# A change to a kernel

A Trainium2 kernel in raw Bass. Each change is traced through the code before it is run; then its result is given, and at the end why.

## The inputs

From the reference program:

~~~python
D_MODEL = 1024
BATCH = 1
SEQ = 1024
DEPTH = 1
MIX_WIDTH = D_MODEL
ATTN_HEAD_DIM = 64
ATTN_WIDTH = MIX_WIDTH // 2
ATTN_HEADS = ATTN_WIDTH // ATTN_HEAD_DIM
ATTN_KV_HEADS = ATTN_HEADS // 4
ATTN_KV_WIDTH = ATTN_KV_HEADS * ATTN_HEAD_DIM
WINDOW = 128
ATTN_BLOCK = 128
HGRN_KEY_DIM = 128
HGRN_WIDTH = MIX_WIDTH - ATTN_WIDTH
HGRN_HEADS = HGRN_WIDTH // HGRN_KEY_DIM
HGRN_VAL_DIM = HGRN_WIDTH // HGRN_HEADS
HGRN_KEY_WIDTH = HGRN_HEADS * HGRN_KEY_DIM
CHUNK = 64
IN_SPLITS = (ATTN_WIDTH, ATTN_KV_WIDTH, ATTN_KV_WIDTH, HGRN_KEY_WIDTH, HGRN_KEY_WIDTH, HGRN_WIDTH, HGRN_WIDTH)
IN_COLS = sum(IN_SPLITS)
IN_OFFSETS = tuple(int(s) for s in np.cumsum(IN_SPLITS)[:-1])
D_FF = ((8 * D_MODEL) // 3 + 255) // 256 * 256
CONV_WIDTH = 3
N_MOD = 6
EPS = 1e-6
POOL_WIDTH = D_MODEL // 2
POOL_WINDOWS = (2, 4, 8, 16)
N_POOL_GROUPS = len(POOL_WINDOWS)
POOL_GROUP_DIM = POOL_WIDTH // N_POOL_GROUPS
DIFF_HEAD_DIM = 64
N_DIFF_HEADS = D_MODEL // (4 * DIFF_HEAD_DIM)
def setup_inputs(seed=0):
    out = dict(first_inputs(seed))
    for name, value in second_inputs(seed + 1).items():
        if name != "x":
            out[name + "_2"] = value
    return out
def setup_inputs(seed=0):
    import zlib
    import numpy as np
    out = dict(_drawn_inputs(seed))
    spreads = {}
    factors = {'mix_norm_g': 3.098,
     'attn_sinks': 64.0,
     'attn_out_g': 9.968,
     'hgrn_lb_logits': 6.619,
     'hgrn_out_g': 5.482,
     'ffn_norm_g': 3.048,
     'conv_b': 8.0,
     'lam_q1_2': 5.934,
     'lam_k1_2': 5.034,
     'lam_q2_2': 64.0,
     'lam_k2_2': 64.0}
    for name, (base, spread) in spreads.items():
        noise = np.random.default_rng([zlib.crc32(name.encode()), seed]).standard_normal(out[name].shape)
        drawn = base * np.exp(spread * noise) if base else spread * noise
        out[name] = jnp.asarray(drawn.astype(out[name].dtype))
    for name, factor in factors.items():
        out[name] = (out[name] * factor).astype(out[name].dtype)
    return out
~~~

## The kernel

This version passes the check below. Parts that the changes do not touch are left out, as marked.

~~~python
import numpy as np
import concourse.bass as bass
from concourse import mybir
from concourse.alu_op_type import AluOpType as ALU
F32 = mybir.dt.float32
F32R = mybir.dt.float32r
U32 = mybir.dt.uint32
ACT = mybir.ActivationFunctionType
AX = mybir.AxisListType
P = 128
D = 1024
T = 1024
KD = D // P
NB = T // P
HALF = 512
FF = 2816
# ... lines 17 to 19 left out
HEADS = 4
DH = 64
WINDOWS = (2, 4, 8, 16)
LEVELS = 7
NEG = -1e30
FAR = 1e32
F_TINY = 2.0 ** -63
SLOPE_STEP = 2.0 ** (-8.0 / HEADS)
# ... lines 28 to 37 stand in the diff
                      ("hgrn_g", 4), ("ffn_g", 8), ("cw0", FT), ("cw1", FT), ("cw2", FT), ("cb", FT), ("final_g", 8),
                      ("pool_scale", 4), ("subln", 1), ("pre_g", 8), ("post_g", 8), ("fpre_g", 8), ("fpost_g", 8)):
# ... lines 40 to 42 left out
C_IDENT, C_AMASK, C_LMASK, C_DIST = 0, 128, 384, 384 + LEVELS * 64
C_CNT = C_DIST + T
NCONST = C_CNT + 4 * 16
U_IN, U_OUT = 0, IN_TILES
# ... lines 47 to 56 left out
def build(nc, wstream, x_t, ada, cols_d, const_d, sinks_d, lams_d, pool_mix, x_spill, out, upto=99):
    base = 16512
    K = 1024
# ... lines 60 to 62 left out
    w_hi = [at(f"w_hi{s}", [P, 1024], F32R, 8 * K + 4 * K * s) for s in range(2)]
    w_lo = [at(f"w_lo{s}", [P, 1024], F32R, 16 * K + 4 * K * s) for s in range(2)]
# ... lines 65 to 70 left out
    const = small("const", NCONST)
    cols = small("cols", NCOLS)
    sinks = small("sinks", 8)
    lams = small("lams", 256)
    ones = small("ones", 1)
# ... lines 76 to 80 left out
    lb = small("lb", 4)
    one_minus_lb = small("one_minus_lb", 4)
    subln8 = small("subln8", 1)
    neg_lam = small("neg_lam", 1)
    lam_s = small("lam_s", 4)
# ... lines 86 to 91 left out
    at_max = small("at_max", 8)
    at_neg = small("at_neg", 8)
    at_es = small("at_es", 8)
    at_sum = small("at_sum", 8)
    at_rec = small("at_rec", 8)
    at_ssq = small("at_ssq", 8)
    at_rms = small("at_rms", 8)
    at_rinv = small("at_rinv", 8)
# ... lines 100 to 109 left out
    h_hi = at("h_hi", [P, KD, T], F32R, A0)
    h_lo = at("h_lo", [P, KD, T], F32R, A0 + 32 * K)
    ada_first = at("ada_first", [P, ADA_FIRST, KD, ADA_CHUNK], F32, A0)
    hb = at("hb", [P, 16, T], F32, A0)
    XW0 = A0 + 64 * K
    xw = at("xw", [P, 26, T], F32, XW0)
    x = xw[:, 0:KD, :]
    W0 = XW0 + 32 * K
    def wk(name, shape, dtype, kib):
# ... lines 119 to 126 stand in the diff
    y_acc = wk("y_acc", [P, KD, T], F32, 4)
    conv_u = wk("conv_u", [P, T], F32, 32)
# ... lines 129 to 153 left out
    ps = [nc.alloc_psum_tensor(f"ps{s}", [P, T], F32) for s in range(4)]
    ident = const[:, C_IDENT:C_IDENT + P]
    def col(name, n=0, w=1):
        return cols[:, COLS[name][0] + n:COLS[name][0] + n + w]
    def colv(name):
        return cols[:, COLS[name][0]:COLS[name][0] + COLS[name][1]].rearrange("p (n a) -> p n a", a=1)
    def half(t, h):
        return t[:, h * HALF:(h + 1) * HALF]
    def sem(name):
        return nc.alloc_semaphore(name)
    class Chain:
# ... lines 165 to 168 left out
        def step(self, ins):
            ins.then_inc(self.s, 1)
            self.n += 1
        def wait(self, back=0):
            self.eng.wait_ge(self.s, self.value() - back if back else self.value())
        def enter(self, i, per):
            self.base, self.n, self.i, self.per = self.base + self.n, 0, i, per
        def leave(self, trips):
            assert self.n == self.per, (self.n, self.per)
            self.base, self.n, self.i = self.base + self.per * trips, 0, None
# ... lines 179 to 185 stand in the diff
    ada_rest_ready, ada_rest_acc, ada_rest_sum, mod_rest = (sem("ada_rest_ready"), sem("ada_rest_acc"),
                                                            sem("ada_rest_sum"), sem("mod_rest"))
    sq_ready, sq_added, stat_ready, rms_ready, rinv_ready, rb_ready = (
# ... lines 189 to 194 stand in the diff
    hg_vs, hg_vt, hg_v, hg_kt, hg_ktok, hg_kv, hg_ss, hg_s, hg_cp, hg_o, hg_oc, hg_sq = (
        sem(n) for n in ("hg_vs", "hg_vt", "hg_v", "hg_kt", "hg_ktok", "hg_kv", "hg_ss", "hg_s", "hg_cp", "hg_o",
                         "hg_oc", "hg_sq"))
    hg_sum, hg_root, hg_on, hg_ot, hg_done = (sem(n) for n in ("hg_sum", "hg_root", "hg_on", "hg_ot", "hg_done"))
# ... lines 199 to 205 stand in the diff
    ffn = [{n: sem(f"ffn{b}_{n}") for n in ("conv0", "conv", "silu", "act", "hi", "act_ready", "dn_full",
                                            "dn_free")} for b in (1, 2)]
    fin_x = sem("fin_x")
    spilled = sem("spilled")
    pl_free, pl_w, pl_pooled, pl_mixed, pl_hi, pl_ready = (
        sem(n) for n in ("pl_free", "pl_w", "pl_pooled", "pl_mixed", "pl_hi", "pl_ready"))
# ... lines 212 to 215 left out
        sem(n) for n in ("vd_t", "vd_ready", "df_qs", "df_s", "df_m", "df_ex", "df_a", "df_t", "df_atr",
                         "df_pv", "df_oc"))
# ... lines 218 to 221 left out
        sem(n) for n in ("o2_free", "x_back2", "post_scaled", "post_added"))
    lam_ready, lam_exp = sem("lam_ready"), sem("lam_exp")
    lam_loaded, sinks_loaded = sem("lam_loaded"), sem("sinks_loaded")
# ... lines 225 to 230 left out
    def _(sp):
        def load_unit(u, s, first=False):
            if not first:
                sp.wait_ge(w_split, 2 * u - 2)
# ... lines 235 to 247 stand in the diff
                load_unit(2 * i + s, s)
            load_ada(i)
        with sp.Fori(ADA_REST, UPTO.get(upto, UNITS) // 2) as i:
            for s in range(2):
                load_unit(2 * i + s, s)
    @block.gpsimd
# ... lines 254 to 259 stand in the diff
            if not first:
                pool.wait_ge(unit_done, u - 1)
            pool.tensor_tensor(w_hi[s][:, :], raw[s][:, :], ones[:, :].broadcast_to([P, 1024]),
                               ALU.mult).then_inc(w_split, 1)
# ... lines 264 to 272 left out
    def _(pe):
        def unit_tile(ps_out, s, nk, off, hi, lo, first_k=0, start=True, stop=True):
            for k in range(nk):
# ... lines 276 to 281 left out
                for h in range(2):
                    sl = slice(h * HALF, (h + 1) * HALF)
                    mm = pe.matmul(ps_out[:, sl], w_lo[s][:, wsl], hi[:, first_k + k, sl], start=False, stop=z)
            return mm
        def gemm_pair(i, u0, hi, lo, free):
            for s in range(2):
                pe.wait_ge(w_split, 2 * (2 * i + (u0 + s)) + 2)
# ... lines 289 to 301 stand in the diff
        def branch(u0, hi, lo, full, free):
            with pe.Fori(0, 2) as i:
                for s in range(2):
                    pe.wait_ge(w_split, 2 * (2 * i + (u0 + s)) + 2)
# ... lines 306 to 308 left out
        def norm(n):
            pe.wait_ge(sq_added, KD * (n + 1))
            for j in range(NB):
                mm = pe.matmul(ps[3][:, j:j + 1], sq_sum[:, j * P:(j + 1) * P], ones[:, :], start=True, stop=True)
            mm.then_inc(stat_ready, 1)
            pe.wait_ge(rinv_ready, n + 1)
            for j in range(NB):
                mm = pe.matmul(ps[2][:, j * P:(j + 1) * P], rinv[:, j:j + 1].broadcast_to([P, P]), ident,
                               start=True, stop=True)
            mm.then_inc(rb_ready, 1)
        def transposes(dst, src, n=NB):
            for j in range(n):
# ... lines 321 to 347 stand in the diff
            pe.wait_ge(hg_vs, h + 1)
            pe.wait_ge(hg_sq, h + 1)
# ... lines 350 to 384 left out
        for h in range(HEADS):
            pe.wait_ge(hg_on, h + 1)
            pe.wait_ge(hg_done, h - 1) if h >= 2 else None
# ... lines 388 to 442 stand in the diff
        first_pair(U_OUT, h_hi, h_lo, mixed_ready, 0)
        gemm(KD, U_OUT, h_hi, h_lo, out_free, first=1)
# ... lines 445 to 479 left out
        gemm(4, U_POOL, h_hi, h_lo, pl_free, first=1)
# ... lines 481 to 497 left out
        def diff_scores(h, i):
# ... lines 499 to 502 left out
            for c in range(2):
                rows = slice(DH * c, DH * (c + 1))
                for k0 in range(0, nk, HALF):
                    k1 = min(nk, k0 + HALF)
                    mm = pe.matmul(ps[c][:, k0:k1], df_q[rows, i % 2, :], df_k[rows, k0:k1], start=True, stop=True)
# ... lines 508 to 523 stand in the diff
            gate_half(h, 0)
# ... lines 525 to 547 left out
        first_pair(U_OUT2, h_hi, h_lo, mx_ready, 0, dst=(ps[2], ps[3]))
        gemm(KD, U_OUT2, h_hi, h_lo, o2_free, first=1)
# ... lines 550 to 556 left out
    def _(act):
        chain = Chain(act, act_chain)
        def norm(n, src, ready):
            for k in range(KD):
                ready(k)
                if k >= 2:
                    act.wait_ge(sq_added, KD * n + k - 1)
                act.activation(sq[k % 2][:, :], src[:, k, :], ACT.Square).then_inc(sq_ready, 1)
            act.wait_ge(stat_ready, n + 1)
            act.activation(rms[:, :], ps[3][:, 0:NB], ACT.Sqrt, bias=eps[:, :], scale=1.0 / D).then_inc(rms_ready, 1)
        def norm_split(m, shift=None):
            for k in range(KD):
# ... lines 569 to 601 stand in the diff
        k_e, k_tok, q_e, v_tok, v_stage = (hb[:, n, :] for n in (6, 7, 8, 9, 13))
        act.sem_inc(hg_sq, 1)
        with act.Fori(0, HEADS) as h:
            act.activation(v_stage, xw[:, T_I + h, :], ACT.Copy).then_inc(hg_vs, 1)
# ... lines 606 to 621 left out
            act.activation(d_s[0], ps[0][:, :], ACT.Square).then_inc(hg_oc, 1)
            act.activation(xw[:, T_I + h, :], ps[0][:, :], ACT.Copy).then_inc(hg_sq, 1)
        act.wait_ge(hg_sum, HEADS)
# ... lines 625 to 654 stand in the diff
        act.wait_ge(at_out, HEADS)
        act.dma_start(x, x_t).then_inc(x_back, 16)
        for k in range(KD):
            act.activation(h_hi[:, k, :], xw[:, T_G + k, :], ACT.Copy).then_inc(mixed_hi, 1)
# ... lines 659 to 713 left out
        for base_t, sc, dst in ((0, DH ** -0.5, qo), (4, 1.0, df_kv[:, :, 0, :]), (8, 1.0, vt)):
# ... lines 715 to 781 left out
    def _(dve):
        chain = Chain(dve, dve_chain)
# ... lines 784 to 790 left out
        def norm(n, added=KD - 1):
            for k in range(added, KD):
                add_square(n, k)
            dve.wait_ge(rms_ready, n + 1)
            dve.reciprocal(rinv[:, :], rms[:, :]).then_inc(rinv_ready, 1)
            dve.wait_ge(rb_ready, n + 1)
        def norm_split(m, src, gain, shift=None):
# ... lines 798 to 805 left out
            for k in range(KD):
                if k >= 2:
                    low(k - 2)
                    dve.wait_ge(h_ready, KD * m + k - 1)
                dve.scalar_tensor_tensor(sq[k % 2][:, :], src[:, k, :], gain(k), ps[2][:, :], ALU.mult,
# ... lines 811 to 829 stand in the diff
                for hh in range(2):
                    sl = slice(hh * w, (hh + 1) * w)
                    if k == 0:
                        ins = dve.tensor_scalar(dst[:, sl], src[:, k, sl], cond[:, 0:1], None, ALU.mult)
                    else:
                        chain.wait(1)
                        ins = dve.scalar_tensor_tensor(dst[:, sl], src[:, k, sl], cond[:, k:k + 1], dst[:, sl],
                                                       ALU.mult, ALU.add)
                    if inc is not None and k == KD - 1 and hh == 1:
# ... lines 839 to 873 stand in the diff
        chain.step(dve.memset(resets.rearrange("p (c t) -> p c t", c=NB)[:, :, 0:1], 0.0))
        chain.wait()
        dve.wait_ge(hg_act, 1)
        for h in range(HEADS):
            dve.tensor_scalar(xw[:, T_F + h, :], xw[:, T_F + h, :], one_minus_lb[:, h:h + 1], lb[:, h:h + 1],
# ... lines 879 to 884 stand in the diff
        lmask = const[:, C_LMASK:C_LMASK + LEVELS * 64].bitcast(U32).rearrange("p (l t) -> p l t", l=LEVELS)
        def copy_scores(h, lv):
            dve.wait_ge(const_ready, 16)
# ... lines 888 to 966 left out
        hg_gate(2)
# ... lines 968 to 1028 stand in the diff
            dve.wait_ge(mixed_hi, k + 1)
            dve.tensor_tensor(h_lo[:, k, :], xw[:, T_G + k, :], h_hi[:, k, :].bitcast(F32),
                              ALU.subtract).then_inc(mixed_ready, 1)
# ... lines 1032 to 1133 left out
        bias = const[:, C_DIST:C_DIST + T]
# ... lines 1135 to 1174 left out
        for first, gate in ((0, gate_a), (HEADS // 2, gate_b_tile)):
# ... lines 1176 to 1229 left out
        norm(4, added=0)
        dve.wait_ge(x_back2, 16)
        post(0, y2, "post_g", post_t, squares=5)
        norm(5, added=KD - 2)
# ... lines 1234 to 1261 left out
def up_units(w):
    k, n = w.shape
    return w.reshape(k // P, P, n // P, P).transpose(2, 1, 0, 3).reshape(n // P, P, k)
# ... lines 1265 to 1267 left out
def ffn_units(first, second, down):
    a, b = up_units(first), up_units(second)
    d = down.reshape(FG, 2, P, 2, 4, P).transpose(0, 3, 2, 4, 1, 5).reshape(FT, P, D)
    order = [a[0], b[0], a[1], b[1]]
    for i in range(1, FG):
        order += [a[2 * i], b[2 * i], d[2 * i - 2], d[2 * i - 1], a[2 * i + 1], b[2 * i + 1]]
    return np.stack(order + [d[FT - 2], d[FT - 1]])
def kernel(**inputs):
# ... lines 1276 to 1278 left out
    heads = np.arange(D // 2).reshape(2, HEADS, DH).transpose(1, 0, 2).reshape(-1)
    w_in, b_in = v["w_in"][0], v["b_in"][0]
# ... lines 1281 to 1291 stand in the diff
    assert wstream.shape == (UNITS, P, D)
    cw = v["conv_w"][0]
# ... lines 1294 to 1319 left out
~~~

## The check

Each version is built for the chip and then run in the instruction-level simulator with its race detector on. The run must end, and the outputs must be finite and agree with the reference within bounds. A version can fail by a data race, a semaphore race, a deadlock, NaN or inf, wrong values, a read of memory that it has not written, or a refusal by the build. The simulator fills memory that was never written with NaN and refuses most reads of bytes that still belong to an earlier tile. The race detector takes semaphore waits and drains, with what follows from them, as order. Queue order serves between TensorE's matmuls and transposes, except in the row-tile case below; on another engine it does not order a compute instruction's write after an earlier compute instruction's read, whatever the distance. It also counts as data races, when nothing orders them, two engines on one PSUM bank and 32-partition quadrant, reads included; two matmuls from different row tiles of one tiling mode into one bank and quadrant; and two Pool instructions in which different Q7 cores both read or both write the same 16 partitions, the cores being counted from each operand's start partition. A wait on an engine's compute instruction covers its earlier compute instructions. Most reads of SBUF or PSUM bytes last written under another tensor's name are refused, padding included.

## Change 1, to the kernel above

~~~diff
--- before.py
+++ after.py
@@ -28,10 +28,12 @@
 LAMBDA_INIT = 0.2
 T_F, T_Q, T_I, T_G, T_QA, T_KA, T_VA = 0, 4, 8, 12, 16, 20, 21
 IN_TILES = 22
+ATTN_UNITS = 6
 M_SHIFT, M_SCALE, M_GATE, M_SHIFT_F, M_SCALE_F, M_GATE_F = (8 * n for n in range(6))
 ADA_CHUNK = 512
 ADA_FIRST = 4
 ADA_REST = 8
+ADA_BLOCKS = ADA_REST - 3
 COLS = {}
 _n = 0
 for _name, _width in (("c", 8), ("ada_b", 48), ("mix_g", 8), ("b_in", 22), ("attn_g", 4), ("lb0", 4), ("lb1", 4),
@@ -119,8 +121,13 @@
         return at(name, shape, dtype, W0 + int(kib * K))
     def xk(name, shape, dtype, kib):
         return at(name, shape, dtype, XW0 + int(kib * K))
-    ada_rest = wk("ada_rest", [P, KD, ADA_CHUNK], F32, 56)
-    ada_acc = wk("ada_acc", [P, ADA_CHUNK], F32, 72)
+    ada_rest = xk("ada_rest", [P, KD, ADA_CHUNK], F32, 4 * T_G)
+    at_p = [xk(f"at_p{j}", [P, T], F32, 88 + 4 * j) for j in range(2)]
+    at_pt_s = [xk("at_pt0", [P, T], F32, 96), xw[:, T_VA, :]]
+    va_tok = xk("va_tok", [P, NB, P], F32, 100)
+    at_qs = xk("at_qs", [P, HALF], F32, 104)
+    at_ks = xk("at_ks", [P, 256], F32, 106)
+    at_scr = xk("at_scr", [P, NB, HALF], F32, 88)
     ada_acc4 = wk("ada_acc4", [P, ADA_FIRST, ADA_CHUNK], F32, 4)
     sq = [wk(f"sq{s}", [P, T], F32, 64 + 4 * s) for s in range(2)]
     sq_sum = wk("sq_sum", [P, T], F32, 0)
@@ -179,7 +186,8 @@
     raw_ready = [sem(f"raw_ready{s}") for s in range(2)]
     w_split = sem("w_split")
     unit_done = sem("unit_done")
-    cols_ready, const_ready, x_ready = sem("cols_ready"), sem("const_ready"), sem("x_ready")
+    cols_ready, const_ready = sem("cols_ready"), sem("const_ready")
+    x_ready = [sem(f"x_ready{j}") for j in range(2)]
     ada_first_ready = [sem(f"ada_first_ready{j}") for j in range(ADA_FIRST)]
     cond_ready, ones_ready, eps_ready = sem("cond_ready"), sem("ones_ready"), sem("eps_ready")
     ada_first_acc, ada_first_sum, mod_first = sem("ada_first_acc"), sem("ada_first_sum"), sem("mod_first")
@@ -189,6 +197,7 @@
         sem("sq_ready"), sem("sq_added"), sem("stat_ready"), sem("rms_ready"), sem("rinv_ready"), sem("rb_ready"))
     nrm_scaled, nrm_hi, h_ready = sem("nrm_scaled"), sem("nrm_hi"), sem("h_ready")
     in_free = sem("in_free")
+    fill_full, fill_used = sem("fill_full"), sem("fill_used")
     f_ready, g_ready, hg_act = sem("f_ready"), sem("g_ready"), sem("hg_act")
     hg_zero, hg_k, hg_b, hg_d, hg_qe, hg_e, hg_qem, hg_kem, hg_p = (
         sem(n) for n in ("hg_zero", "hg_k", "hg_b", "hg_d", "hg_qe", "hg_e", "hg_qem", "hg_kem", "hg_p"))
@@ -199,7 +208,7 @@
     va_t, va_ready = sem("va_t"), sem("va_ready")
     at_q, at_s, at_m, at_e, at_t, at_pt, at_o, at_done = (
         sem(n) for n in ("at_q", "at_s", "at_m", "at_e", "at_t", "at_pt", "at_o", "at_done"))
-    at_sumsq, at_root, at_on, at_ot, at_out = (sem(n) for n in ("at_sumsq", "at_root", "at_on", "at_ot", "at_out"))
+    at_root, at_inv, at_on, at_ot, at_out = (sem(n) for n in ("at_root", "at_inv", "at_on", "at_ot", "at_out"))
     mixed_hi, mixed_ready = sem("mixed_hi"), sem("mixed_ready")
     x_back = sem("x_back")
     out_free = sem("out_free")
@@ -235,13 +244,15 @@
             sp.dma_start(raw[s][:, :], wstream[u, :, :]).then_inc(raw_ready[s], 16)
         def load_ada(j, first=False):
             if not first:
-                sp.wait_ge(ada_rest_acc, j)
+                sp.wait_ge(ada_rest_sum, j)
             sp.dma_start(ada_rest[:, :, :], ada[ADA_FIRST + j, :, :, :]).then_inc(ada_rest_ready, 16)
         sp.dma_start(cols[:, :], cols_d).then_inc(cols_ready, 16)
-        sp.dma_start(x, x_t).then_inc(x_ready, 16)
-        for s in range(2):
-            load_unit(s, s, first=True)
-        sp.wait_ge(h_ready, KD)
+        for j in range(2):
+            sp.dma_start(x[:, 4 * j:4 * j + 4, :], x_t[:, 4 * j:4 * j + 4, :]).then_inc(x_ready[j], 16)
+        for j in range(ADA_FIRST):
+            sp.dma_start(ada_first[:, j, :, :], ada[j, :, :, :]).then_inc(ada_first_ready[j], 16)
+            if j % 2:
+                load_unit(j // 2, j // 2, first=True)
         load_ada(0, first=True)
         with sp.Fori(1, ADA_REST) as i:
             for s in range(2):
@@ -254,6 +265,13 @@
     def _(pool):
         pool.memset(ones[:, :], 1.0).then_inc(ones_ready, 1)
         pool.memset(eps[:, :], EPS).then_inc(eps_ready, 1)
+        for k in range(KD):
+            pool.wait_ge(sq_ready, k + 1)
+            if k == 0:
+                pool.tensor_copy(sq_sum[:, :], sq[0][:, :]).then_inc(sq_added, 1)
+            else:
+                pool.wait_ge(sq_added, k)
+                pool.tensor_tensor(sq_sum[:, :], sq_sum[:, :], sq[k % 2][:, :], ALU.add).then_inc(sq_added, 1)
         pool.wait_ge(ones_ready, 1)
         def split(u, s, i, first=False):
             pool.wait_ge(raw_ready[s], 16 * i + 16)
@@ -289,13 +307,27 @@
                 pe.wait_ge(free, 2 * i + (s + 1))
                 unit_tile(ps[s], s, KD, 0, hi, lo).then_inc(unit_done, 1)
         def first_pair(u0, hi, lo, ready, count, dst=(ps[0], ps[1])):
-            pe.wait_ge(w_split, 2 * u0 + 4)
-            for k in range(KD):
-                pe.wait_ge(ready, count + k + 1)
-                for s in range(2):
+            lead = 2
+            pe.wait_ge(w_split, 2 * u0 + 2)
+            for n in range(KD + lead):
+                for s, k in ((0, n), (1, n - lead)):
+                    if not 0 <= k < KD:
+                        continue
+                    if s == 0:
+                        pe.wait_ge(ready, count + k + 1)
+                    elif k == 0:
+                        pe.wait_ge(w_split, 2 * u0 + 4)
                     mm = unit_tile(dst[s], s, 1, k * P, hi, lo, first_k=k, start=(k == 0), stop=(k == KD - 1))
                     if k == KD - 1:
                         mm.then_inc(unit_done, 1)
+        def unit_half(dst, s, hf, hi, lo):
+            sl = slice(hf * HALF, (hf + 1) * HALF)
+            for k in range(KD):
+                wsl = slice(k * P, (k + 1) * P)
+                pe.matmul(dst, w_hi[s][:, wsl], hi[:, k, sl], start=(k == 0), stop=False)
+                pe.matmul(dst, w_hi[s][:, wsl], lo[:, k, sl], start=False, stop=False)
+                mm = pe.matmul(dst, w_lo[s][:, wsl], hi[:, k, sl], start=False, stop=(k == KD - 1))
+            return mm
         def gemm(units, u0, hi, lo, free, first=0):
             with pe.Fori(first, units // 2) as i:
                 gemm_pair(i, u0, hi, lo, free)
@@ -321,27 +353,89 @@
                 mm = pe.transpose(dst[:, j * P:(j + 1) * P], src[:, j * P:(j + 1) * P], ident)
             return mm
         pe.wait_ge(ones_ready, 1)
+        pe.wait_ge(const_ready, 16)
+        norm(0)
         pe.wait_ge(ada_first_acc, 1)
         for j in range(16):
             mm = pe.matmul(ps[3][:, 16 + j:17 + j], ada_acc4[:, j // 4, (j % 4) * P:(j % 4 + 1) * P], ones[:, :],
                            start=True, stop=True)
         mm.then_inc(ada_first_sum, 1)
-        pe.wait_ge(const_ready, 16)
-        norm(0)
+        def ada_chunk(j):
+            pe.wait_ge(ada_rest_acc, j + 1)
+            for n in range(4):
+                mm = pe.matmul(ps[3][:, HALF + n:HALF + n + 1], ada_rest[:, 0, n * P:(n + 1) * P], ones[:, :],
+                               start=True, stop=True)
+            mm.then_inc(ada_rest_sum, 1)
         pe.wait_ge(mod_first, 1)
         first_pair(U_IN, h_hi, h_lo, h_ready, 0)
-        with pe.Fori(1, ADA_REST + 1) as i:
+        ada_chunk(0)
+        with pe.Fori(1, ATTN_UNITS // 2) as i:
             gemm_pair(i, U_IN, h_hi, h_lo, in_free)
-            pe.wait_ge(ada_rest_acc, i)
-            for j in range(4):
-                mm = pe.matmul(ps[3][:, j:j + 1], ada_acc[:, j * P:(j + 1) * P], ones[:, :], start=True, stop=True)
-            mm.then_inc(ada_rest_sum, 1)
-        with pe.Fori(ADA_REST + 1, IN_TILES // 2) as i:
-            gemm_pair(i, U_IN, h_hi, h_lo, in_free)
+            ada_chunk(i)
+        pe.wait_ge(in_free, 2 + 1)
+        transposes(ps[2], xw[:, T_VA, :]).then_inc(va_t, 1)
+        def fill(n, f):
+            if f % 2 == 0:
+                pe.wait_ge(w_split, 4 * n + (2 * (U_IN + ATTN_UNITS + f // 2) + 2))
+            pe.wait_ge(fill_used, 4 * n + (f + 1))
+            mm = unit_half(half(ps[3], 1), f // 2, f % 2, h_hi, h_lo)
+            mm.then_inc(unit_done if f % 2 else fill_full, 1)
+        def window(n, first=False, with_ada=False):
+            kcs = (1,) if first else (0, 1)
+            def turn(j):
+                pe.wait_ge(at_e, 2 * n + (j + 1))
+                pe.wait_ge(at_pt, 2 * n + (j + 1))
+                for kc in kcs:
+                    for g in range(HEADS):
+                        mm = pe.transpose(ps[2][:, (kc * HEADS + g) * P:(kc * HEADS + g + 1) * P],
+                                          at_p[j][:, g * 256 + kc * P:g * 256 + (kc + 1) * P], ident)
+                mm.then_inc(at_t, 1)
+            def values(j):
+                pe.wait_ge(at_pt, 2 * n + (j + 2))
+                if not (first and j == 0):
+                    pe.wait_ge(at_done, 2 * n + j)
+                for g in range(HEADS):
+                    for kc in kcs:
+                        rhs = (va_tok[:, 0, DH * j:DH * (j + 1)] if first
+                               else va_tok[:, n + (kc - 1), DH * j:DH * (j + 1)])
+                        mm = pe.matmul(ps[3][:, j * 256 + g * DH:j * 256 + (g + 1) * DH],
+                                       at_pt_s[j][:, (kc * HEADS + g) * P:(kc * HEADS + g + 1) * P], rhs,
+                                       start=(kc == kcs[0]), stop=(kc == 1))
+                mm.then_inc(at_o, 1)
+            pe.wait_ge(at_q, n + 1)
+            for j in range(2):
+                rows = slice(DH * j, DH * (j + 1))
+                for g in range(HEADS):
+                    if first:
+                        mm = pe.matmul(ps[j][:, g * 256 + P:(g + 1) * 256], at_qs[rows, g * P:(g + 1) * P],
+                                       xw[rows, T_KA, 0:P], start=True, stop=True)
+                    else:
+                        mm = pe.matmul(ps[j][:, g * 256:(g + 1) * 256], at_qs[rows, g * P:(g + 1) * P],
+                                       at_ks[rows, :], start=True, stop=True)
+                mm.then_inc(at_s, 1)
+            if with_ada:
+                pe.wait_ge(mod_rest, n + 3)
+            fill(n, 0)
+            fill(n, 1)
+            turn(0)
+            fill(n, 2)
+            values(0)
+            turn(1)
+            fill(n, 3)
+            values(1)
+            if with_ada:
+                pe.wait_ge(fill_used, 4 * n + 5)
+                ada_chunk(n + 3)
+        window(0, first=True, with_ada=True)
+        with pe.Fori(1, ADA_BLOCKS) as n:
+            window(n, with_ada=True)
+        pe.wait_ge(mod_rest, ADA_REST)
+        with pe.Fori(ADA_BLOCKS, NB) as n:
+            window(n)
         if upto < 2:
             return
-        pe.wait_ge(in_free, IN_TILES + 2)
-        pe.wait_ge(mod_rest, ADA_REST)
+        pe.wait_ge(at_done, 2 * NB)
+        pe.wait_ge(fill_used, 4 * NB + 1)
         k_f, b_c, d_s, p_s = hb[:, 0, :], hb[:, 1, :], (hb[:, 2, :], hb[:, 3, :]), (hb[:, 4, :], hb[:, 5, :])
         k_e, k_tok, q_e, v_tok, s_t, state, v_stage = (hb[:, n, :] for n in (6, 7, 8, 9, 10, 11, 13))
         with pe.Fori(0, HEADS) as h:
@@ -388,55 +482,11 @@
             transposes(ps[h % 2], hb[:, h % 2, :]).then_inc(hg_ot, 1)
         if upto < 3:
             return
-        pe.wait_ge(hg_done, HEADS)
-        transposes(ps[0], xw[:, T_VA, :]).then_inc(va_t, 1)
-        pe.wait_ge(va_ready, 1)
-        q_s, k_s, p_t = hb[:, 4, 0:HALF], hb[:, 4, HALF:HALF + 256], [hb[:, 7 + j, :] for j in range(2)]
-        at_p = [hb[:, 5 + j, :] for j in range(2)]
-        va_tok = hb[:, 3, :].rearrange("p (n f) -> p n f", n=NB)
-        def window(n, first=False):
-            kcs = (1,) if first else (0, 1)
-            pe.wait_ge(at_q, n + 1)
-            pe.wait_ge(va_ready, 1)
-            for j in range(2):
-                for g in range(HEADS):
-                    rows = slice(DH * j, DH * (j + 1))
-                    if first:
-                        mm = pe.matmul(ps[j][:, g * 256 + P:(g + 1) * 256], q_s[rows, g * P:(g + 1) * P],
-                                       xw[rows, T_KA, 0:P], start=True, stop=True)
-                    else:
-                        mm = pe.matmul(ps[j][:, g * 256:(g + 1) * 256], q_s[rows, g * P:(g + 1) * P],
-                                       k_s[rows, :], start=True, stop=True)
-                mm.then_inc(at_s, 1)
-            for j in range(2):
-                pe.wait_ge(at_e, 2 * n + (j + 1))
-                if not (first and j == 0):
-                    pe.wait_ge(at_pt, 2 * n + j)
-                for kc in kcs:
-                    for g in range(HEADS):
-                        mm = pe.transpose(ps[2][:, (kc * HEADS + g) * P:(kc * HEADS + g + 1) * P],
-                                          at_p[j][:, g * 256 + kc * P:g * 256 + (kc + 1) * P], ident)
-                mm.then_inc(at_t, 1)
-                pe.wait_ge(at_pt, 2 * n + (j + 1))
-                if not first:
-                    pe.wait_ge(at_done, 2 * n + (j - 1))
-                for g in range(HEADS):
-                    for kc in kcs:
-                        rhs = (va_tok[:, 0, DH * j:DH * (j + 1)] if first
-                               else va_tok[:, n + (kc - 1), DH * j:DH * (j + 1)])
-                        mm = pe.matmul(ps[3][:, j * HALF + g * DH:j * HALF + (g + 1) * DH],
-                                       p_t[j][:, (kc * HEADS + g) * P:(kc * HEADS + g + 1) * P], rhs,
-                                       start=(kc == kcs[0]), stop=(kc == 1))
-                mm.then_inc(at_o, 1)
-        window(0, first=True)
-        with pe.Fori(1, NB) as n:
-            window(n)
-        at_oall = hb[:, 9:13, :].rearrange("p a n -> p (a n)").rearrange("p (n g f) -> p n g f", n=NB, g=HEADS)
         pe.wait_ge(at_on, 1)
         for g in range(HEADS):
             pe.wait_ge(at_out, g - 1) if g >= 2 else None
             for n in range(NB):
-                mm = pe.transpose(ps[g % 2][:, n * P:(n + 1) * P], at_oall[:, n, g, :], ident)
+                mm = pe.transpose(ps[2 + g % 2][:, n * P:(n + 1) * P], xw[:, T_QA + g, n * P:(n + 1) * P], ident)
             mm.then_inc(at_ot, 1)
         if upto < 4:
             return
@@ -508,16 +558,10 @@
             mm.then_inc(df_s, 1)
         def gate_half(h, i):
             s, hf = i // 2 % 2, i % 2
-            sl = slice(hf * HALF, (hf + 1) * HALF)
-            dst = half(ps[3], 1)
             if hf == 0:
                 pe.wait_ge(w_split, 8 * h + (2 * (U_GATE + i // 2) + 2))
             pe.wait_ge(gate_tanh, NB * h + (i + 1))
-            for k in range(KD):
-                wsl = slice(k * P, (k + 1) * P)
-                pe.matmul(dst, w_hi[s][:, wsl], h_hi[:, k, sl], start=(k == 0), stop=False)
-                pe.matmul(dst, w_hi[s][:, wsl], h_lo[:, k, sl], start=False, stop=False)
-                mm = pe.matmul(dst, w_lo[s][:, wsl], h_hi[:, k, sl], start=False, stop=(k == KD - 1))
+            mm = unit_half(half(ps[3], 1), s, hf, h_hi, h_lo)
             mm.then_inc(unit_done if hf else gate_full, 1)
         with pe.Fori(0, HEADS) as h:
             diff_scores(h, 0)
@@ -569,33 +613,73 @@
                 act.wait_ge(nrm_scaled, KD * m + k + 1)
                 act.activation(h_hi[:, k, :], sq[k % 2][:, :], ACT.Identity,
                                bias=(mod[:, shift + k:shift + k + 1] if shift is not None else 0.0)).then_inc(nrm_hi, 1)
-        for j in range(ADA_FIRST):
-            act.dma_start(ada_first[:, j, :, :], ada[j, :, :, :]).then_inc(ada_first_ready[j], 16)
         act.dma_start(const[:, :], const_d).then_inc(const_ready, 16)
         act.dma_start(sinks[:, :], sinks_d.partition_broadcast(P)).then_inc(sinks_loaded, 16)
         act.dma_start(lams[:, :], lams_d.partition_broadcast(P)).then_inc(lam_loaded, 16)
         act.wait_ge(cols_ready, 16)
         act.activation(cond[:, :], col("c", 0, 8), ACT.Silu).then_inc(cond_ready, 1)
+        act.wait_ge(eps_ready, 1)
+        norm(0, x, lambda k: act.wait_ge(x_ready[k // 4], 16))
+        act.wait_ge(mod_first, 1)
+        norm_split(0, M_SHIFT)
         act.wait_ge(lam_ready, 1)
         act.activation(lb[:, :], one_minus_lb[:, :], ACT.Sigmoid).then_inc(lam_exp, 1)
         act.activation(lam_s[:, 2:4], lam_s[:, 0:2], ACT.Exp).then_inc(lam_exp, 1)
-        act.wait_ge(eps_ready, 1)
-        norm(0, x, lambda k: act.wait_ge(x_ready, 16))
-        act.wait_ge(mod_first, 1)
-        norm_split(0, M_SHIFT)
         act.sem_inc(in_free, 2)
-        with act.Fori(0, IN_TILES // 2) as i:
+        for s, t in enumerate((T_VA, T_KA)):
+            act.wait_ge(unit_done, U_IN + s + 1)
+            act.activation(xw[:, t, :], ps[s][:, :], ACT.Identity, bias=col("b_in", t)).then_inc(in_free, 1)
+        with act.Fori(1, ATTN_UNITS // 2) as i:
             for s in range(2):
                 act.wait_ge(unit_done, 2 * i + (U_IN + s + 1))
                 act.wait_ge(cols_ready, 16)
-                act.activation(xw[:, 2 * i + s, :], ps[s][:, :], ACT.Identity,
-                               bias=colv("b_in")[:, 2 * i + s, :]).then_inc(in_free, 1)
-        if upto < 2:
-            return
-        act.wait_ge(in_free, IN_TILES + 2)
+                act.activation(xw[:, 2 * i + (T_QA + s - 2), :], ps[s][:, :], ACT.Identity,
+                               bias=colv("b_in")[:, 2 * i + (T_QA + s - 2), :]).then_inc(in_free, 1)
+        act.wait_ge(va_t, 1)
+        act.activation(va_tok[:, :, :], ps[2][:, :].rearrange("p (n f) -> p n f", n=NB), ACT.Copy).then_inc(at_pt, 1)
+        act.sem_inc(fill_used, 1)
+        def window(n, first=False):
+            lo = P if first else 0
+            def exps(j):
+                act.wait_ge(at_m, 2 * n + (j + 1))
+                for g in range(HEADS):
+                    part = at_p[j][:, g * 256 + lo:(g + 1) * 256]
+                    act.activation(part, part, ACT.Exp, bias=at_neg[:, 4 * j + g:4 * j + g + 1],
+                                   accum_out=at_sum[:, 4 * j + g:4 * j + g + 1])
+                act.activation(at_es[:, 4 * j:4 * j + 4], at_es[:, 4 * j:4 * j + 4], ACT.Exp).then_inc(at_e, 1)
+            def turned(j):
+                act.wait_ge(at_t, 2 * n + (j + 1))
+                act.activation(at_pt_s[j][:, 4 * lo:], ps[2][:, 4 * lo:], ACT.Copy).then_inc(at_pt, 1)
+            def filled(f):
+                s, hf = f // 2, f % 2
+                if hf:
+                    act.wait_ge(unit_done, 2 * n + (U_IN + ATTN_UNITS + s + 1))
+                else:
+                    act.wait_ge(fill_full, 2 * n + (s + 1))
+                act.wait_ge(cols_ready, 16)
+                act.activation(xw[:, 2 * n + s, hf * HALF:(hf + 1) * HALF], half(ps[3], 1), ACT.Identity,
+                               bias=colv("b_in")[:, 2 * n + s, :]).then_inc(fill_used, 1)
+            exps(0)
+            filled(0)
+            exps(1)
+            filled(1)
+            turned(0)
+            filled(2)
+            turned(1)
+            filled(3)
+        window(0, first=True)
+        with act.Fori(1, ADA_BLOCKS) as n:
+            window(n)
+        act.wait_ge(fill_used, 4 * ADA_BLOCKS + 1)
         act.activation(xw[:, T_F:T_F + 4, :], xw[:, T_F:T_F + 4, :], ACT.Sigmoid).then_inc(hg_act, 1)
         act.activation(xw[:, T_Q:T_Q + 4, :], xw[:, T_Q:T_Q + 4, :], ACT.Silu).then_inc(hg_act, 1)
+        with act.Fori(ADA_BLOCKS, NB) as n:
+            window(n)
+        if upto < 2:
+            return
+        act.wait_ge(fill_used, 4 * NB + 1)
         act.activation(xw[:, T_G:T_G + 4, :], xw[:, T_G:T_G + 4, :], ACT.Silu).then_inc(hg_act, 1)
+        act.wait_ge(at_done, 2 * NB)
         act.wait_ge(f_ready, 2 * HEADS)
         act.activation(xw[:, 22:26, :], xw[:, 22:26, :], ACT.Ln).then_inc(g_ready, 1)
         b_c, d_s, p_s = hb[:, 1, :], (hb[:, 2, :], hb[:, 3, :]), (hb[:, 4, :], hb[:, 5, :])
@@ -625,30 +709,22 @@
         act.activation(hg_rms[:, :], hg_ssq[:, :], ACT.Sqrt, bias=eps[:, :], scale=1.0 / P).then_inc(hg_root, 1)
         if upto < 3:
             return
-        va_stage = hb[:, 3, :]
-        act.wait_ge(va_t, 1)
-        act.activation(va_stage, ps[0][:, :], ACT.Copy).then_inc(va_ready, 1)
-        at_p = [hb[:, 5 + j, :] for j in range(2)]
-        p_t = [hb[:, 7 + j, :] for j in range(2)]
-        def window(n, first=False):
-            lo = P if first else 0
-            for j in range(2):
-                act.wait_ge(at_m, 2 * n + (j + 1))
-                for g in range(HEADS):
-                    part = at_p[j][:, g * 256 + lo:(g + 1) * 256]
-                    act.activation(part, part, ACT.Exp, bias=at_neg[:, 4 * j + g:4 * j + g + 1],
-                                   accum_out=at_sum[:, 4 * j + g:4 * j + g + 1])
-                act.activation(at_es[:, 4 * j:4 * j + 4], at_es[:, 4 * j:4 * j + 4], ACT.Exp).then_inc(at_e, 1)
-                act.wait_ge(at_t, 2 * n + (j + 1))
-                act.activation(p_t[j][:, 4 * lo:], ps[2][:, 4 * lo:], ACT.Copy).then_inc(at_pt, 1)
-        window(0, first=True)
-        with act.Fori(1, NB) as n:
-            window(n)
-        act.wait_ge(at_sumsq, NB)
+        act.wait_ge(hg_d, 8 * HEADS)
+        act.wait_ge(at_done, 2 * NB)
+        o_blocks = xw[:, T_QA:T_QA + 4, :].rearrange("p g (n f) -> p n g f", n=NB)
+        for n in range(NB):
+            ins = act.activation(at_scr[:, n, :].rearrange("p (g f) -> p g f", g=HEADS), o_blocks[:, n, :, :], ACT.Square,
+                                 accum_out=at_ssq[:, n:n + 1])
+        ins.then_inc(at_root, 1)
+        act.wait_ge(at_root, 1)
         act.activation(at_rms[:, :], at_ssq[:, :], ACT.Sqrt, bias=eps[:, :], scale=1.0 / (4 * P)).then_inc(at_root, 1)
+        act.wait_ge(at_inv, 1)
+        for n in range(NB):
+            ins = act.activation(o_blocks[:, n, :, :], o_blocks[:, n, :, :], ACT.Copy, scale=at_rinv[:, n:n + 1])
+        ins.then_inc(at_on, 1)
         for g in range(HEADS):
             act.wait_ge(at_ot, g + 1)
-            act.activation(xw[:, T_QA + g, :], ps[g % 2][:, :], ACT.Copy, scale=col("attn_g", g)).then_inc(at_out, 1)
+            act.activation(xw[:, T_QA + g, :], ps[2 + g % 2][:, :], ACT.Copy, scale=col("attn_g", g)).then_inc(at_out, 1)
         if upto < 4:
             return
         act.wait_ge(hg_done, HEADS)
@@ -811,19 +887,6 @@
                                          ALU.mult).then_inc(nrm_scaled, 1)
             low(KD - 2)
             low(KD - 1)
-        dve.wait_ge(cols_ready, 16)
-        dve.wait_ge(lam_loaded, 16)
-        chain.step(dve.tensor_tensor(one_minus_lb[:, :], col("lb0", 0, 4), col("lb1", 0, 4), ALU.subtract))
-        chain.step(dve.tensor_tensor_reduce(lams[:, 0:64], lams[:, 0:64], lams[:, 64:128], 1.0, 0.0, ALU.mult,
-                                            ALU.add, lam_s[:, 0:1]))
-        dve.tensor_tensor_reduce(lams[:, 128:192], lams[:, 128:192], lams[:, 192:256], 1.0, 0.0, ALU.mult,
-                                 ALU.add, lam_s[:, 1:2]).then_inc(lam_ready, 1)
-        dve.wait_ge(lam_exp, 2)
-        chain.step(dve.tensor_scalar(one_minus_lb[:, :], lb[:, :], -1.0, 1.0, ALU.mult, ALU.add))
-        chain.step(dve.tensor_tensor(neg_lam[:, :], lam_s[:, 3:4], lam_s[:, 2:3], ALU.subtract))
-        chain.step(dve.tensor_scalar(subln8[:, :], col("subln"), 1.0 - LAMBDA_INIT, None, ALU.mult))
-        chain.wait()
-        chain.step(dve.tensor_scalar(neg_lam[:, :], neg_lam[:, :], -LAMBDA_INIT, None, ALU.add))
         def ada_sum(dst, src, inc=None):
             w = ADA_CHUNK // 2
             for k in range(KD):
@@ -839,35 +902,108 @@
                         ins.then_inc(inc, 1)
                     else:
                         chain.step(ins)
+        dve.wait_ge(cols_ready, 16)
         dve.wait_ge(cond_ready, 1)
         for j in range(ADA_FIRST):
             dve.wait_ge(ada_first_ready[j], 16)
             ada_sum(ada_acc4[:, j, :], ada_first[:, j, :, :], ada_first_acc if j == ADA_FIRST - 1 else None)
+            if j == ADA_FIRST - 2:
+                norm(0, added=KD)
         dve.wait_ge(ada_first_sum, 1)
         chain.step(dve.tensor_tensor(mod[:, 0:16], ps[3][:, 16:32], col("ada_b", 0, 16), ALU.add))
         chain.wait()
         dve.scalar_tensor_tensor(gain_m[:, :], mod[:, M_SCALE:M_SCALE + 8], 1.0, col("mix_g", 0, 8), ALU.add,
                                  ALU.mult).then_inc(mod_first, 1)
-        norm(0, added=0)
         dve.wait_ge(mod_first, 1)
         norm_split(0, x, lambda k: gain_m[:, k:k + 1], M_SHIFT)
+        dve.wait_ge(lam_loaded, 16)
+        chain.step(dve.tensor_tensor(one_minus_lb[:, :], col("lb0", 0, 4), col("lb1", 0, 4), ALU.subtract))
+        chain.step(dve.tensor_tensor_reduce(lams[:, 0:64], lams[:, 0:64], lams[:, 64:128], 1.0, 0.0, ALU.mult,
+                                            ALU.add, lam_s[:, 0:1]))
+        dve.tensor_tensor_reduce(lams[:, 128:192], lams[:, 128:192], lams[:, 192:256], 1.0, 0.0, ALU.mult,
+                                 ALU.add, lam_s[:, 1:2]).then_inc(lam_ready, 1)
+        dve.wait_ge(lam_exp, 2)
+        chain.step(dve.tensor_scalar(one_minus_lb[:, :], lb[:, :], -1.0, 1.0, ALU.mult, ALU.add))
+        chain.step(dve.tensor_tensor(neg_lam[:, :], lam_s[:, 3:4], lam_s[:, 2:3], ALU.subtract))
+        chain.step(dve.tensor_scalar(subln8[:, :], col("subln"), 1.0 - LAMBDA_INIT, None, ALU.mult))
+        chain.wait()
+        chain.step(dve.tensor_scalar(neg_lam[:, :], neg_lam[:, :], -LAMBDA_INIT, None, ALU.add))
         mod_v = mod[:, 16:48].rearrange("p (j n) -> p j n", n=4)
         ada_b_v = col("ada_b", 16, 32).rearrange("p (j n) -> p j n", n=4)
-        with dve.Fori(0, ADA_REST) as j:
-            chain.enter(j, 2 * KD - 1)
+        ADA_STEPS = 2 * KD - 1
+        def ada_products(j):
             dve.wait_ge(ada_rest_ready, 16 * j + 16)
-            ada_sum(ada_acc, ada_rest, ada_rest_acc)
-            chain.leave(ADA_REST)
+            ada_sum(ada_rest[:, 0, :], ada_rest, ada_rest_acc)
+        def ada_mod(j):
             dve.wait_ge(ada_rest_sum, j + 1)
-            dve.tensor_tensor(mod_v[:, j, :], ps[3][:, 0:4], ada_b_v[:, j, :], ALU.add).then_inc(mod_rest, 1)
+            dve.tensor_tensor(mod_v[:, j, :], ps[3][:, HALF:HALF + 4], ada_b_v[:, j, :], ALU.add).then_inc(mod_rest, 1)
+        ada_products(0)
+        ada_mod(0)
+        with dve.Fori(1, ATTN_UNITS // 2) as i:
+            chain.enter(i - 1, ADA_STEPS)
+            ada_products(i)
+            chain.leave(ATTN_UNITS // 2 - 1)
+            ada_mod(i)
+        k_s = at_ks[:, :]
+        q_s = at_qs[:, :].rearrange("p (g t) -> p g t", g=HEADS)
+        p_v = [at_p[j][:, :].rearrange("p (g t) -> p g t", g=HEADS) for j in range(2)]
+        o_v = xw[:, T_QA:T_QA + 4, :].rearrange("p g (n j f) -> p n g j f", n=NB, j=2)
+        amask = const[:, C_AMASK:C_AMASK + 256].rearrange("p (a t) -> p a t", a=1)
+        dve.wait_ge(sinks_loaded, 16)
+        dve.wait_ge(in_free, ATTN_UNITS + 2)
+        WIN = 10
+        def window(n, first=False, with_ada=False):
+            lo = P if first else 0
+            w = 256 - lo
+            q_in = xw[:, T_QA:T_QA + 4, 0:P] if first else xw[:, T_QA:T_QA + 4, bass.ds(n * P, P)]
+            if not first:
+                dve.tensor_copy(k_s, xw[:, T_KA, bass.ds(n * P - P, 256)])
+            dve.tensor_scalar(q_s, q_in, DH ** -0.5, None, ALU.mult).then_inc(at_q, 1)
+            for j in range(2):
+                hd = slice(4 * j, 4 * j + 4)
+                dve.wait_ge(at_s, 2 * n + (j + 1))
+                chain.step(dve.tensor_tensor(p_v[j][:, :, lo:], ps[j][:, :].rearrange("p (g t) -> p g t", g=HEADS)[:, :, lo:],
+                                             amask[:, :, lo:].broadcast_to([P, HEADS, w]), ALU.add))
+                chain.wait()
+                chain.step(dve.tensor_reduce(at_max[:, hd], p_v[j][:, :, lo:], AX.X, ALU.max))
+                chain.wait()
+                chain.step(dve.tensor_tensor(at_max[:, hd], at_max[:, hd], sinks[:, hd], ALU.max))
+                chain.wait()
+                dve.tensor_tensor(at_es[:, hd], sinks[:, hd], at_max[:, hd], ALU.subtract)
+                dve.tensor_scalar(at_neg[:, hd], at_max[:, hd], -1.0, None, ALU.mult).then_inc(at_m, 1)
+            if with_ada:
+                ada_products(n + 3)
+            for j in range(2):
+                hd = slice(4 * j, 4 * j + 4)
+                dve.wait_ge(at_e, 2 * n + (j + 1))
+                chain.step(dve.tensor_tensor(at_sum[:, hd], at_sum[:, hd], at_es[:, hd], ALU.add))
+                chain.wait()
+                chain.step(dve.reciprocal(at_rec[:, hd], at_sum[:, hd]))
+                chain.wait()
+                dve.wait_ge(at_o, 2 * n + (j + 1))
+                o_out = o_v[:, 0, :, j, :] if first else o_v[:, n, :, j, :]
+                dve.tensor_tensor(o_out, ps[3][:, j * 256:(j + 1) * 256].rearrange("p (g f) -> p g f", g=HEADS),
+                                  at_rec[:, hd].rearrange("p (g a) -> p g a", a=1).broadcast_to([P, HEADS, DH]),
+                                  ALU.mult).then_inc(at_done, 1)
+            if with_ada:
+                ada_mod(n + 3)
+        window(0, first=True, with_ada=True)
+        with dve.Fori(1, ADA_BLOCKS) as n:
+            chain.enter(n - 1, WIN + ADA_STEPS)
+            window(n, with_ada=True)
+            chain.leave(ADA_BLOCKS - 1)
         dve.wait_ge(mod_rest, ADA_REST)
         dve.scalar_tensor_tensor(gain_f[:, :], mod[:, M_SCALE_F:M_SCALE_F + 8], 1.0, col("ffn_g", 0, 8), ALU.add,
                                  ALU.mult).then_inc(mod_rest, 1)
+        with dve.Fori(ADA_BLOCKS, NB) as n:
+            chain.enter(n - ADA_BLOCKS, WIN)
+            window(n)
+            chain.leave(NB - ADA_BLOCKS)
         if upto < 2:
             return
         k_f, b_c, d_s, p_s = hb[:, 0, :], hb[:, 1, :], (hb[:, 2, :], hb[:, 3, :]), (hb[:, 4, :], hb[:, 5, :])
         k_e, q_e, s_t, state, resets = (hb[:, n, :] for n in (6, 8, 10, 11, 12))
-        dve.wait_ge(in_free, IN_TILES + 2)
+        dve.wait_ge(unit_done, IN_TILES)
         chain.step(dve.memset(resets, 1.0))
         chain.step(dve.memset(s_t, 0.0))
         chain.wait(1)
@@ -879,6 +1015,7 @@
                               ALU.mult, ALU.add).then_inc(f_ready, 1)
         for h in range(HEADS):
             dve.wait_ge(f_ready, h + 1)
+            dve.wait_ge(at_done, 2 * NB)
             dve.tensor_scalar(xw[:, 22 + h, :], xw[:, T_F + h, :], F_TINY, None, ALU.max).then_inc(f_ready, 1)
         dve.wait_ge(hg_act, 3)
         dve.wait_ge(g_ready, 1)
@@ -968,61 +1105,8 @@
         hg_gate(3)
         if upto < 3:
             return
-        k_s = hb[:, 4, HALF:HALF + 256]
-        q_s = hb[:, 4, 0:HALF].rearrange("p (g t) -> p g t", g=HEADS)
-        at_p = [hb[:, 5 + j, :].rearrange("p (g t) -> p g t", g=HEADS) for j in range(2)]
-        at_oall = hb[:, 9:13, :].rearrange("p a n -> p (a n)").rearrange("p (n g j f) -> p n g j f", n=NB, g=HEADS, j=2)
-        at_scr = hb[:, 13, 0:HALF]
-        amask = const[:, C_AMASK:C_AMASK + 256].rearrange("p (a t) -> p a t", a=1)
-        dve.wait_ge(sinks_loaded, 16)
-        WIN = 10
-        def window(n, first=False):
-            lo = P if first else 0
-            w = 256 - lo
-            q_in = xw[:, T_QA:T_QA + 4, 0:P] if first else xw[:, T_QA:T_QA + 4, bass.ds(n * P, P)]
-            if not first:
-                dve.tensor_copy(k_s, xw[:, T_KA, bass.ds(n * P - P, 256)])
-            dve.tensor_scalar(q_s, q_in, DH ** -0.5, None, ALU.mult).then_inc(at_q, 1)
-            for j in range(2):
-                hd = slice(4 * j, 4 * j + 4)
-                dve.wait_ge(at_s, 2 * n + (j + 1))
-                chain.step(dve.tensor_tensor(at_p[j][:, :, lo:], ps[j][:, :].rearrange("p (g t) -> p g t", g=HEADS)[:, :, lo:],
-                                             amask[:, :, lo:].broadcast_to([P, HEADS, w]), ALU.add))
-                chain.wait()
-                chain.step(dve.tensor_reduce(at_max[:, hd], at_p[j][:, :, lo:], AX.X, ALU.max))
-                chain.wait()
-                chain.step(dve.tensor_tensor(at_max[:, hd], at_max[:, hd], sinks[:, hd], ALU.max))
-                chain.wait()
-                dve.tensor_tensor(at_es[:, hd], sinks[:, hd], at_max[:, hd], ALU.subtract)
-                dve.tensor_scalar(at_neg[:, hd], at_max[:, hd], -1.0, None, ALU.mult).then_inc(at_m, 1)
-            for j in range(2):
-                hd = slice(4 * j, 4 * j + 4)
-                dve.wait_ge(at_e, 2 * n + (j + 1))
-                chain.step(dve.tensor_tensor(at_sum[:, hd], at_sum[:, hd], at_es[:, hd], ALU.add))
-                chain.wait()
-                chain.step(dve.reciprocal(at_rec[:, hd], at_sum[:, hd]))
-                chain.wait()
-                dve.wait_ge(at_o, 2 * n + (j + 1))
-                o_out = at_oall[:, 0, :, j, :] if first else at_oall[:, n, :, j, :]
-                dve.tensor_tensor(o_out, ps[3][:, j * HALF:j * HALF + 256].rearrange("p (g f) -> p g f", g=HEADS),
-                                  at_rec[:, hd].rearrange("p (g a) -> p g a", a=1).broadcast_to([P, HEADS, DH]),
-                                  ALU.mult).then_inc(at_done, 1)
-        window(0, first=True)
-        with dve.Fori(1, NB) as n:
-            chain.enter(n - 1, WIN)
-            window(n)
-            chain.leave(NB - 1)
-        dve.wait_ge(at_done, 2 * NB)
-        o_flat = hb[:, 9:13, :].rearrange("p a n -> p (a n)").rearrange("p (n f) -> p n f", n=NB)
-        for n in range(NB):
-            dve.tensor_tensor_reduce(at_scr, o_flat[:, n, :], o_flat[:, n, :], 1.0, 0.0, ALU.mult, ALU.add,
-                                     at_ssq[:, n:n + 1]).then_inc(at_sumsq, 1)
-            dve.wait_ge(at_sumsq, n + 1)
-        dve.wait_ge(at_root, 1)
-        chain.step(dve.reciprocal(at_rinv[:, :], at_rms[:, :]))
-        chain.wait()
-        dve.tensor_tensor(o_flat, o_flat, at_rinv[:, :].rearrange("p (n a) -> p n a", a=1).broadcast_to([P, NB, HALF]),
-                          ALU.mult).then_inc(at_on, 1)
+        dve.wait_ge(at_root, 2)
+        dve.reciprocal(at_rinv[:, :], at_rms[:, :]).then_inc(at_inv, 1)
         if upto < 4:
             return
         for k in range(KD):
@@ -1281,11 +1365,13 @@
     offs = np.cumsum([0, 512, 128, 128, 512, 512, 512, 512])
     seg = {n: np.arange(offs[i], offs[i + 1]) for i, n in enumerate(("qa", "ka", "va", "q", "f", "i", "g"))}
     order = np.concatenate([seg["f"], seg["q"], seg["i"], seg["g"], heads, seg["ka"], seg["va"]])
+    in_units = up_units(w_in[:, order])
+    in_units = np.concatenate([in_units[[T_VA, T_KA]], in_units[T_QA:T_KA], in_units[:T_QA]])
     rows_out = np.concatenate([np.arange(512, 1024), heads])
     w2 = v["w_in_2"][0]
     wu, wd = v["w_up"][0], v["w_down"][0]
     wstream = np.concatenate([
-        up_units(w_in[:, order]), up_units(v["w_out"][0][rows_out]), ffn_units(wu[:, :FF], wu[:, FF:], wd),
+        in_units, up_units(v["w_out"][0][rows_out]), ffn_units(wu[:, :FF], wu[:, FF:], wd),
         up_units(w2[:, 0:512]), branch_units(v["w_branch_a_2"][0]), up_units(w2[:, 512:2048]),
         up_units(w2[:, 2048:4096]), branch_units(v["w_branch_b_2"][0]),
         up_units(v["w_out_2"][0]), ffn_units(v["w_ffn_gate_2"][0], v["w_ffn_up_2"][0], v["w_ffn_down_2"][0])])
~~~

### Trace

1. Hunks in order.
 - Constants: ATTN_UNITS=6, ADA_BLOCKS=5.
 - Layout: `ada_rest` goes to XW0+48K..64K (tiles 12-15). `at_p` takes tiles 22 and 23, `at_pt0` tile 24, `va_tok` tile 25, `at_qs`/`at_ks` 104K..107K, and `at_scr` 88K..104K. `at_pt_s[1]` is tile 21.
 - Semaphores: `x_ready` becomes a pair; `fill_full`, `fill_used`, `at_inv` are new.
 - SP: loads reordered, `load_ada` waits on `ada_rest_sum`, `h_ready` wait dropped.
 - Pool: sums the squares of norm 0.
 - PE: staggered `first_pair`, `unit_half`, attention windows with projection fills ahead of HGRN.
 - ACT and DVE: matching windows; the attention RMS moves to ACT.
 - Host: the unit order becomes VA, KA, QA, then tiles 0..15.

2. Space. The furthest new byte is XW0+107K; `ada_acc` ended at W0+72K+2K = XW0+106K. Bytes: 16512 + 24576 weights + 7680 const + 972 cols + 1060 for `sinks`, `lams`, `ones` + 312 for the other printed smalls = 51112. With 171·1024 = 175104 that is 226216, against 229376. The hidden smalls' lines are left out, and the scale of the printed ones (4 to 48 columns each) suggests they fit.

3. Startup. Does Pool's sum order its buffers? Pool waits `sq_ready` k+1 and its own `sq_added` k; ACT rewrites `sq[k % 2]` only at `sq_added` k-1, so the read of k-2 is over. PE's norm waits for 8. DVE enters `norm(0, added=KD)` after chunk 2 of `ada_first`; PE needs that `rinv_ready` before `ada_first_acc`. DVE reaches it using only DMAs, so there is no cycle. In bank 6, ACT reads `ps[3][:, 0:NB]` before `rms_ready`, then DVE and `rinv_ready`, then PE writes columns 16..31: ordered.

4. `load_ada(0)` has no wait. Are tiles 12-15 in use then? x is tiles 0-7, `sq_sum` tile 8, `ada_acc4` tiles 9-10, `sq` tiles 24-25. Nothing printed is there. `ada_first` overlies `h_hi`/`h_lo`, but ACT and DVE write those after `mod_first`, after the last product.

5. In-place `ada_sum(ada_rest[:, 0, :], ada_rest, ...)`. At k=0 source and destination match elementwise; each later half uses `chain.wait(1)`. Steps: 16 instructions less the one with `inc` = 15 = ADA_STEPS. Window steps: 3+3+2+2 = 10 = WIN; the combined loop has 25. The reload of j waits for `ada_rest_sum` j, so PE and, through `ada_rest_acc`, DVE have finished reading.

6. `first_pair`: slot 0 runs k=n, slot 1 k=n-2. Slot 0 needs w_split 2, slot 1 needs 4. At n=2 slot 1 takes k=0, whose `ready` was already passed. The last trip is n=9 with k=7 on slot 1, so `unit_done` rises in unit order.

7. Projection order. Units 0,1 go to VA and KA; ACT's `2 * i + (T_QA + s - 2)` gives 16,17 for i=1 and 18,19 for i=2. The host array matches. Fills put units 2n+6+s in tiles 2n+s: n=0 tiles 0,1; n=7 tiles 14,15. unit_done: 6+16 = 22 = IN_TILES. `in_free` is 2+6 = 8, the wait DVE makes. VA's transpose waits for 3.

8. Loads versus windows. Window n needs ada n+3, issued after units 2n+6 and 2n+7. The latter waits for w_split 4n+12, i.e. units through 2n+5; splitting 2n+5 needs unit_done 2n+4, reached before window n. `ada_rest_sum` n+3 comes from window n-1, or for n=0 from `ada_chunk(2)` in the loop ahead of the windows. n=0 and n=4 both work; then the plain loop takes units 16 and up.

9. Deadlock in a window? PE: scores, fill 0, fill 1, turn 0, fill 2, values 0, turn 1, fill 3, values 1. ACT: exps 0, filled 0, exps 1, filled 1, turned 0, filled 2, turned 1, filled 3. Fill f waits `fill_used` 4n+f+1, reached by the previous `filled`. Turn 0 needs at_pt 2n+1, with va's copy as the first; turn 1 needs turned 0; values 1 needs turned 1 and at_done 2n+1. DVE's ada products stand between at_m and at_e and need only the DMA. Every wait points backwards.

10. Bank 7 (`half(ps[3], 1)`). Could DVE's `ada_mod` read meet a fill or ACT's read? `ada_chunk` waits `fill_used` 4n+5, so all four ACT reads are done. The next window's fill follows `mod_rest` n+4, or 8 before window 5. Closed by those two waits. Bank 6: values j=1 waits at_done 2n+1, j=0 waits 2n, so DVE's read is over. The Trainium skill's PSUM page says different banks run clean together, which covers DVE on bank 6 beside ACT on bank 7.

11. Row tiles: j=0 uses partitions 0-63 into ps[0], j=1 uses 64-127 into ps[1], hence different banks. at_s rises in order since the skill's TensorE page has matmuls complete in program order.

12. Reuse. `at_qs` is rewritten after at_s 2n+2; `at_p` after at_o 2n+2, issued behind both turns. `at_pt_s[j]` is rewritten after at_t of the next window, which follows values j. The output goes into tiles 16-19, columns n·128+j·64: q's own columns. DVE's read of them precedes its write through at_q, PE, at_s. First window writes only columns from 128 of each group, and kc=1 reads just those. `amask`: PE's `const_ready` wait reaches DVE through at_s.

13. Tiles 12,13 are filled in window 6; `ada_rest` ended in window 4. HGRN's hb overlies h: DVE's memset waits unit_done 22, ACT's last `filled` waits 22 too. Tiles 22-25 are written after at_done 16, so PE's reads of `at_p`, `at_pt0` and `va_tok` are over.

14. RMS. Squares sum over (g, f) for each n with scale 1/512, `at_root` 1 orders them before Sqrt, DVE waits 2, and `at_inv` orders the in-place scaling. `at_scr` overwrites the log gates after hg_d 32; hg_d's increments are left out, so that total cannot be checked. Scaling precedes `at_on`; the transposes use ps[2] and ps[3]. DVE's `at_inv` stands behind `hg_gate(3)`, covering its earlier PSUM reads. The removed PE wait on hg_done guarded ps[0] and ps[1], whose next use follows `mixed_ready`, behind ACT's `act.wait_ge(hg_done, HEADS)`.

15. Weighing. No printed line yields a fault. The riskiest new access is `ada_chunk` in bank 7 beside the fills, closed by `pe.wait_ge(fill_used, 4 * n + 5)` and `pe.wait_ge(mod_rest, n + 3)`. Remaining doubt rests on the unseen hg_d total and the exact end of space. The forecast is a pass.

Verdict before the run: it passes the check (chance of passing: 81 in 100).

### Result

The version passed the check.

## Why change 1 passed

A near version deadlocked:

~~~text
DeadlockException: Deadlock detected!
simulate(): machine quiescent with 33 timeline(s) still parked — deadlock:
  core 0 I-442: parked on SemWait { wait: SyncWait { sync_type: semaphore, id: 119, ant_name: Some("ada_rest_acc"), wait_mode: sem_ge_imm, wait_value: Some(1), wait_reg: None }, receive_overhead_ns: 29 }
  core 0 I-4540: parked on SemWait { wait: SyncWait { sync_type: semaphore, id: 103, ant_name: Some("unit_done"), wait_mode: sem_ge_reg, wait_value: None, wait_reg: Some("Activation_tmp_4537") }, receive_overhead_ns: 4 }
[cut]
~~~

From that version to this one:

~~~diff
--- before.py
+++ after.py
@@ -393,6 +393,6 @@
             def values(j):
                 pe.wait_ge(at_pt, 2 * n + (j + 2))
-                if not first:
-                    pe.wait_ge(at_done, 2 * n + (j - 1))
+                if not (first and j == 0):
+                    pe.wait_ge(at_done, 2 * n + j)
                 for g in range(HEADS):
                     for kc in kcs:
@@ -623,4 +623,7 @@
         act.wait_ge(mod_first, 1)
         norm_split(0, M_SHIFT)
+        act.wait_ge(lam_ready, 1)
+        act.activation(lb[:, :], one_minus_lb[:, :], ACT.Sigmoid).then_inc(lam_exp, 1)
+        act.activation(lam_s[:, 2:4], lam_s[:, 0:2], ACT.Exp).then_inc(lam_exp, 1)
         act.sem_inc(in_free, 2)
         for s, t in enumerate((T_VA, T_KA)):
@@ -633,7 +636,4 @@
                 act.activation(xw[:, 2 * i + (T_QA + s - 2), :], ps[s][:, :], ACT.Identity,
                                bias=colv("b_in")[:, 2 * i + (T_QA + s - 2), :]).then_inc(in_free, 1)
-        act.wait_ge(lam_ready, 1)
-        act.activation(lb[:, :], one_minus_lb[:, :], ACT.Sigmoid).then_inc(lam_exp, 1)
-        act.activation(lam_s[:, 2:4], lam_s[:, 0:2], ACT.Exp).then_inc(lam_exp, 1)
         act.wait_ge(va_t, 1)
         act.activation(va_tok[:, :, :], ps[2][:, :].rearrange("p (n f) -> p n f", n=NB), ACT.Copy).then_inc(at_pt, 1)
~~~

It holds because ACT performs the lambda handshake before it needs any projection beyond the first pair. DVE issues `lam_ready` after `norm_split(0, ...)`, then waits `dve.wait_ge(lam_exp, 2)`, and only later runs `ada_products(0)`, which raises `ada_rest_acc`. PE's `ada_chunk(0)` waits `ada_rest_acc` 1 and stands ahead of the gemm loop that makes units 2 to 5. In this version ACT's `act.wait_ge(lam_ready, 1)` and its Sigmoid and Exp stand right after `norm_split(0, M_SHIFT)`, so `lam_exp` reaches 2 without any PE work that stands behind `ada_chunk(0)`.

The near version put those lines after ACT's `Fori(1, ATTN_UNITS // 2)` loop. There ACT waits for `unit_done` 3 at i=1, s=0, PE waits for DVE, and DVE waits for ACT's `lam_exp`: a cycle on every schedule. The first hunk, the `at_done` wait in `values`, plays no part in it, since PE stops at `ada_chunk(0)` before any window. The message names two sides: a wait for `ada_rest_acc` 1, which is `ada_chunk(0)`, and a register-valued `unit_done` wait with `Activation_tmp_4537`, which is likely that loop's first trip. DVE's `lam_exp` wait falls in the cut part, so that third side is likely.

The deciding rule comes from the code: each engine's stream stops at an unmet wait, so the position of a handshake among the others matters.

On a chip. No chip run of this version is shown, and a pass in the simulator leaves that open.

The trace in hindsight. The forecast was right, but no step examined the handshake on which the near version broke. Step 9 traces the wait order inside a window, and holds there; step 3 treats startup without `lam_ready` and `lam_exp`.

Step 3 is false in "DVE reaches it using only DMAs": before the norm DVE also waits `dve.wait_ge(cond_ready, 1)`, which ACT's Silu raises. ACT's Silu needs only `cols_ready`, so no cycle follows.

Step 2 is false in "4 to 48 columns each": apart from `const`, `cols` and `lams`, the printed smalls have 1 to 8 columns. Its additions hold.

Step 15 takes `ada_chunk` in bank 7 as the riskiest access; its closing waits do hold. The pass settles for the simulator the doubts resting on left-out lines: the hidden smalls in step 2 and the `hg_d` total in step 14.

To carry over. When a change puts a new wait of one engine in front of work that another engine needs, follow every startup handshake across all engines from that wait, including small ones such as `lam_ready` and `lam_exp`, and check that no answer stands behind the blocked work.
